# A change to a kernel

A Trainium2 kernel in raw Bass. Each change is traced through the code before it is run; then its result is given, and at the end why.

## The inputs

From the reference program:

~~~python
D_MODEL = 1024
BATCH = 1
SEQ = 2048
DEPTH = 2
GRID_W = 64
CTX_LEN = 256
D_MIX = 1024
FOUR_GROUPS = 4
FOUR_DIM = 64
D_FOUR = FOUR_GROUPS * FOUR_DIM
NA_HEADS = 6
NA_HEAD_DIM = 64
D_NA = NA_HEADS * NA_HEAD_DIM
NA_KH = 8
NA_KW = 16
GLA_HEADS = 4
GLA_DK = 48
GLA_DV = 96
D_GLA_K = GLA_HEADS * GLA_DK
D_GLA_V = GLA_HEADS * GLA_DV
GLA_RANK = 16
GLA_TAU = 16.0
GLA_CHUNK = 64
ROPE_BASE = 10000.0
EPS = 1e-6
IN_SIZES = (D_FOUR, D_FOUR, D_NA, D_NA, D_NA, D_NA, D_GLA_K, D_GLA_K, D_GLA_V, D_GLA_V, GLA_RANK, GLA_RANK)
D_IN = sum(IN_SIZES)
IN_SPLITS = tuple(int(s) for s in np.cumsum(IN_SIZES)[:-1])
_first_inputs = first_inputs
_narrow_inputs = first_inputs
DEPTH_2 = 1
N_HEADS = 8
HEAD_DIM = 64
ATTN_WIDTH = N_HEADS * HEAD_DIM
DILATIONS = ((128, 1), (512, 4), (2048, 16))
BLK = 128
ROPE_THETA = 10000.0
GMLP_GROUPS = 4
GMLP_WIDTH = D_MODEL // 2
GMLP_GROUP_DIM = GMLP_WIDTH // GMLP_GROUPS
CHUNK = 128
IN_COLS = 4 * ATTN_WIDTH + 3 * GMLP_WIDTH
def setup_inputs(seed=0):
    out = dict(first_inputs(seed))
    for name, value in second_inputs(seed + 1).items():
        if name != "x":
            out[name + "_2"] = value
    return out
def setup_inputs(seed=0):
    import zlib
    import numpy as np
    out = dict(_drawn_inputs(seed))
    spreads = {}
    factors = {'ctx': 3.016,
     'q_norm_2': 8.0,
     'k_norm_2': 8.0,
     'ln_v_g_2': 5.587,
     'ln_v_b_2': 6.109,
     'b_spatial_2': 2.918,
     'g_ple_2': 2.861,
     'b_ple_gate_2': 2.991}
    for name, (base, spread) in spreads.items():
        noise = np.random.default_rng([zlib.crc32(name.encode()), seed]).standard_normal(out[name].shape)
        drawn = base * np.exp(spread * noise) if base else spread * noise
        out[name] = __import__('jax').numpy.asarray(drawn.astype(out[name].dtype))
    for name, factor in factors.items():
        out[name] = (out[name] * factor).astype(out[name].dtype)
    return out
~~~

## The kernel

This version passes the check below. Parts that the changes do not touch are left out, as marked.

~~~python
import math
import numpy as np
import concourse.bass as bass
from concourse import mybir
from contextlib import contextmanager
F32 = mybir.dt.float32
F32R = mybir.dt.float32r
I32 = mybir.dt.int32
ALU = mybir.AluOpType
ACT = mybir.ActivationFunctionType
AX = mybir.AxisListType
D = 1024
KC = D // 128
LX, LC = 2048, 256
LT = LX + LC
NT = LT // 128
NX = LX // 128
DEPTH = 2
EPS = 1e-6
D_FOUR, D_NA, D_GK, D_GV = 256, 384, 192, 384
NA_H, NA_D = 6, 64
GRID = 64
ROWS = LX // GRID
KH, KW = 8, 16
GH, GDK, GDV, RANK, CH = 4, 48, 96, 16, 64
# ... lines 26 to 28 left out
HB, HD = 8, 64
WB = 3584
N1, N2 = 128, 16
ORW = 512 + 2 * HB
NEGBIG = -1e30
LOWEST = -3e38
HIGHEST = 3e38
class Phase:
    def __init__(self, nc, name):
        self.nc, self.name = nc, name
    def sb(self, name, shape, dt=F32):
        return self.nc.alloc_sbuf_tensor(f"{self.name}_{name}", list(shape), dt)
    def ps(self, name, shape=(128, 512)):
        return self.nc.alloc_psum_tensor(f"{self.name}_{name}", list(shape), F32)
    def sem(self, name):
        return self.nc.alloc_semaphore(f"{self.name}_{name}")
class Split:
    def __init__(self, alloc, name, shape):
        self.hi, self.lo = alloc(f"{name}_hi", shape, F32R), alloc(f"{name}_lo", shape, F32R)
# ... lines 48 to 58 left out
def bcast_rows(row_ap, n, parts=128):
    return row_ap.rearrange("(a n) -> a n", a=1).to_broadcast([parts, n])
class FirstTokens:
    def __init__(self, P, nc, area, src, eps, stored=None):
        self.nc, self.eps, self.stored = nc, eps, stored
        self.xb = [x.rearrange("p (t d) -> p t d", t=2) for x in (area[:, 0:2 * D], area[:, 2 * D:4 * D])]
        self.ss = P.sb("ss", [128, 2, 4])
        self.x_in = [P.sem(f"x_in{j}") for j in range(3)]
        self.ss_ok, self.xn_ok = P.sem("ss_ok"), P.sem("xn_ok")
        self.src = src
# ... lines 69 to 81 left out
        nc, ss = self.nc, self.ss
# ... lines 83 to 100 left out
        c_in, b_in, z_ok, bz_ok, c_ok, rows_ok, cols_ok, mm_ok = [P.sem(s) for s in (
            "c_in", "b_in", "z_ok", "bz_ok", "c_ok", "rows_ok", "cols_ok", "mm_ok")]
# ... lines 103 to 117 left out
            def _(pool):
                nc.gpsimd.memset(cw[:, :, :], 0.0).then_inc(z_ok, 1)
                nc.gpsimd.memset(brow[:, :], 0.0).then_inc(bz_ok, 1)
            @block.scalar
            def _(act):
                act.wait_ge(c_in, 16)
                act.activation(cs[:, :, :], cs[:, :, :], ACT.Silu)
                act.drain()
                act.wait_ge(z_ok, 1)
                act.activation(cw[:, :, 0:2], cs[:, :, :], ACT.Copy).then_inc(c_ok, 1)
                for h in range(2):
                    tokens.squares(act, h, sq)
# ... lines 130 to 154 left out
                    nc.vector.scalar_tensor_tensor(by_half(keep["scale"][:, :, s]), cols[:, 2:4, :, s], 1.0, by_half(nw[:, :]), ALU.add, ALU.mult)
# ... lines 156 to 164 left out
    def __init__(self, P, nc, io, tables, chunks):
        self.nc, self.io, self.chunks = nc, io, chunks
        self.cs, self.sn = tables[:, 0:LX], tables[:, LX:2 * LX]
        self.perm = P.sb("perm", [128, 128])
        (self.perm_in, self.table_in, self.rot_mm, self.rot_ok) = [P.sem(n) for n in (
            "perm_in", "table_in", "rot_mm", "rot_ok")]
        self.rank_out = [P.sem(f"rank_out{j}") for j in range(2)]
# ... lines 172 to 204 left out
        self.nc, self.io, self.keep = nc, io, keep
        self.start, self.period = 26, 4
        self.chunks = [(0, 2 * D), (0, 2 * D + 512), (1, 2 * D), (1, 2 * D + 512)] + [(1, n * 512) for n in range(4)]
# ... lines 208 to 218 left out
        self.cols, self.rows = self.sums[:, 0:512], self.sums[:, 512:1024]
# ... lines 220 to 223 left out
        io, D2 = self.io, 2 * D
# ... lines 225 to 227 left out
        for j, (l, c0) in enumerate(self.chunks):
# ... lines 229 to 310 left out
            nc.vector.tensor_tensor(self.keep["scale"][:, :, s], self.cols[:, 16 + s:32:2], bc[:, KC:2 * KC], ALU.add)
        dve.drain()
        for s in range(2):
            nc.vector.scalar_tensor_tensor(self.keep["scale"][:, :, s], self.keep["scale"][:, :, s], 1.0, self.nw[:, :], ALU.add, ALU.mult)
class TokenTurn:
    def __init__(self, P, nc, io, hT, ident, scale, area, stored):
        self.stored = stored
        self.nc, self.io, self.hT, self.ident, self.scale = nc, io, hT, ident, scale
        self.NH = LX // 256
        self.xb = [area[:, 2 * D * j:2 * D * (j + 1)].rearrange("p (t d) -> p t d", t=2) for j in range(2)]
        self.tm = [area[:, 4 * D + 512 * j:4 * D + 512 * (j + 1)].rearrange("p (k t) -> p k t", k=2) for j in range(3)]
        self.tp = [P.ps(f"ntp{b}") for b in range(2)]
        self.x_in = [P.sem(f"x_in{j}") for j in range(2)]
        (self.tp_ok, self.tp_dve, self.tp_act, self.first_ok, self.hi_dve, self.hi_act, self.lo_ok) = [P.sem(n) for n in (
            "tp_ok", "tp_dve", "tp_act", "first_ok", "hi_dve", "hi_act", "lo_ok")]
# ... lines 326 to 334 left out
        rows = self.io["z2"][256 * h:256 * (h + 1), D:2 * D].rearrange("(t p) d -> p t d", p=128)
# ... lines 336 to 355 left out
        for kk in (0, 2):
# ... lines 357 to 371 left out
        for kk in (1, 3):
# ... lines 373 to 380 left out
        for kk in (1, 2, 3):
# ... lines 382 to 391 left out
def norm_project_cm(P, nc, tokens, hT, ident, scale_of, shift_of, normed, ahead, w, dst, ends, area, rotation, mod=None):
# ... lines 393 to 600 left out
class FirstChunk:
    def __init__(self, P, src, width):
        self.raw = P.sb("traw", [128, KC, 512])
        self.w_in = P.sem("tw_in")
        self.src, self.width = src, width
    def load(self, sp):
        sp.dma_start(self.raw[:, :, 0:self.width], self.src).then_inc(self.w_in, 16)
class DecaySums:
    def __init__(self, P, nc, l, io, tiles):
        self.nc, self.l, self.io = nc, l, io
        self.z, self.wa, self.ba = P.sb("dz", [128, 512]), P.sb("dwa", [128, 128]), P.sb("dba", [128, 4])
        self.start, self.g, self.s = P.sb("dstart", [128, 512]), P.sb("dg", [128, 512]), P.sb("ds", [128, 512])
        self.bank = [P.ps(f"dbank{j}") for j in range(4)]
        (self.c_in, self.z_in, self.g_mm, self.g_ev, self.ln_ok, self.b_ok, self.b_out) = [P.sem(n) for n in (
            "dc_in", "dz_in", "dg_mm", "dg_ev", "dln_ok", "db_ok", "db_out")]
        self.at = {sum(tiles[:c]) + 3 * j + 1: 5 * c + j for c in range(4) for j in range(5)}
# ... lines 617 to 626 left out
        l, io = self.l, self.io
# ... lines 628 to 660 left out
        act.activation(s, s, ACT.Exp, scale=-1.0)
        act.drain()
        act.activation(s, s, ACT.Ln, bias=1.0).then_inc(self.ln_ok, 1)
# ... lines 664 to 675 left out
def project_tm(P, nc, hT, first, w, dst, widths, funcs, tiles, heads=None, spatial=None, decays=None, turn=None):
    n_chunks, width = len(funcs), max(widths)
# ... lines 678 to 685 left out
    units = {n: u for u, n in enumerate(at[c] + t for c in range(n_chunks) if funcs[c] is None for t in range(tiles[c]))}
    mm_ok, ev = [P.sem(s) for s in ("tmm_ok", "tev")]
    with nc.Block() as block:
# ... lines 689 to 812 left out
        def _(act):
            if turn:
                turn.act(act, 0)
            for c in range(n_chunks):
                for t in range(tiles[c]):
# ... lines 818 to 823 left out
                    if n in units:
                        heads.act(act, units[n], acc[n % 3])
# ... lines 826 to 828 left out
                    act.activation(zo[n % 3][:, 0:widths[c]], acc[n % 3][:, 0:widths[c]], funcs[c]).then_inc(ev, 1)
                    if decays and n in decays.at:
# ... lines 831 to 885 stand in the diff
        wf = P.sb("wf", [128, 2, 256])
        w2 = P.sb("w2", [128, 2, 512])
        fx = P.sb("fx", [128, 2, LT])
        d1 = P.sb("d1", [128, N2, 3, 128])
        d2 = P.sb("d2", [128, 2, 128])
        dc = P.sb("dc", [128, 2, 2, 256])
        ab = P.sb("ab", [128, N2 + 2, 512])
        yo = [P.sb(f"yo{j}", [128, 512]) for j in range(4)]
        fo = [P.sb(f"fo{j}", [128, 256]) for j in range(3)]
        acc = [P.ps(f"acc{b}") for b in range(6)]
        fx_in, w_in, d1_in, d2_in, w2_mm, w2_ok, ab_mm, ab_dve, ab_act, y_mm, y_ev, o_mm, o_ev = [P.sem(s) for s in (
# ... lines 897 to 900 left out
        o_out = [P.sem(f"o_out{j}") for j in range(3)]
        NAB = N2 if na.last else N2 + 2
        LF = LX if na.last else LT
        yrows = io["four_y"].rearrange("(p t) c -> p t c", t=N2)
        NO = 16 if na.last else 16 + 2
        with nc.Block() as block:
            @block.sync
            def _(sp):
                sp.dma_start(dch[:, :, :, :], io["dft_ch"]).then_inc(w_in, 16)
                sp.dma_start(wf[:, :, :], io["w_four"][l:l + 1, :, :, :].rearrange("a p k n -> p (a k) n")).then_inc(w_in, 16)
                sp.dma_start(fx[:, :, 0:LF], io["zcm"][0:2, :, 0:LF].rearrange("c p t -> p c t")).then_inc(fx_in, 16)
                sp.dma_start(d1[:, :, :, :], io["dft_1"]).then_inc(d1_in, 16)
# ... lines 913 to 924 stand in the diff
                for j in range(4):
                    sp.dma_start(ab[:, 4 * j:4 * j + 4, :],
                                 io["four_y"][j * 512:(j + 1) * 512, :].rearrange("(a p) c -> p a c", p=128)).then_inc(yi_in[j], 16)
            @block.gpsimd
            def _(pool):
                na.clear(nc, pool)
                na.scale(nc, pool)
                for n in range(NO):
                    pool.wait_ge(o_ev, n + 1)
                    if n < 16:
                        dst = io["mix"][0:LX, 0:256].rearrange("(a b c) d -> b a c d", a=16, b=16)[n, :, :, :]
                        pool.dma_start(dst, fo[n % 3][:, :]).then_inc(o_out[n % 3], 16)
                    else:
                        pool.dma_start(io["mix"][LX + (n - 16) * 128:LX + (n - 15) * 128, 0:256],
                                       fo[n % 3][:, :]).then_inc(o_out[n % 3], 16)
                for j in range(3):
                    pool.wait_ge(o_out[j], 16 * ((NO + 2 - j) // 3))
            @block.tensor
            def _(pe):
# ... lines 944 to 971 left out
                for n in range(NO):
                    if n >= 2:
                        pe.wait_ge(o_ev, n - 1)
# ... lines 975 to 987 left out
            def _(dve):
# ... lines 989 to 995 left out
                for n in range(NO):
                    dve.wait_ge(o_mm, n + 1)
                    if n >= 3:
                        dve.wait_ge(o_out[n % 3], 16 * (n // 3))
                    nc.vector.tensor_copy(fo[n % 3][:, :], acc[n % 2][:, 0:256]).then_inc(o_ev, 1)
            @block.scalar
            def _(act):
                for t in range(1, NAB, 2):
                    act.wait_ge(ab_mm, t + 1)
                    act.activation(ab[:, t, :], acc[3][:, :], ACT.Copy).then_inc(ab_act, 1)
                for t in range(N2):
                    act.wait_ge(y_mm, t + 1)
                    if t >= 4:
                        act.wait_ge(y_out[t % 4], 16 * (t // 4))
# ... lines 1010 to 1019 stand in the diff
        o = [P.sb(f"o{j}", [128, D_NA]) for j in range(2)]
# ... lines 1021 to 1073 stand in the diff
                    pe.wait_ge(e_ok, n + 1)
                    ks = key_tiles(i)
# ... lines 1076 to 1087 stand in the diff
                def values(p):
                    i, c = units[2 * p][0], p % NPT
                    pe.wait_ge(ta_ev, 2 * p + 2)
# ... lines 1091 to 1101 stand in the diff
                    i, c = units[2 * p][0], p % NPT
                    pe.wait_ge(ot_ev, p + 1)
                    if c == 0 and i >= 1:
# ... lines 1105 to 1110 stand in the diff
                        score_pair(p + 1)
                    if p < NP:
                        transposes(2 * p)
# ... lines 1114 to 1121 stand in the diff
                        transposes(2 * p + 1)
            @block.vector
# ... lines 1124 to 1153 stand in the diff
                    dve.wait_ge(back_mm, NPT * (i + 1))
                    dve.wait_ge(e_ok, NA_H * (i + 1))
                    if i >= 2:
                        dve.wait_ge(o_out[i % 2], 16 * (i // 2))
                    nc.vector.reciprocal(rd[:, i % 2, :], st[:, i % 2, :, 3])
                    dve.drain()
# ... lines 1160 to 1168 stand in the diff
                for n in range(NU + 4):
                    if n + 2 < NU:
# ... lines 1171 to 1175 left out
                    if n >= NA_H and (n - 4) % NA_H == NA_H - 1:
                        out((n - 4) // NA_H)
            @block.scalar
# ... lines 1179 to 1185 stand in the diff
                    m = st[:, i % 2, h, :]
                    act.activation(s_sb[n % 3][:, 0:w], s_sb[n % 3][:, 0:w], ACT.Exp, scale=-1.0, bias=m[:, 1:2],
                                   accum_out=m[:, 3:4]).then_inc(e_ok, 1)
                def values_out(p):
                    act.wait_ge(pv_mm, p + 1)
                    if p >= 2:
                        act.wait_ge(back_mm, p - 1)
                    act.activation(ot[p % 2][:, :], otp[:, 0:128], ACT.Copy).then_inc(ot_ev, 1)
                exps(0)
                for n in range(NU):
# ... lines 1196 to 1199 left out
                    if n % 2 and n >= 2:
                        values_out(n // 2 - 1)
# ... lines 1202 to 1212 stand in the diff
    NO = NX if last_layer else NT
    LQ = LX if last_layer else LT
    fwd = list(range(LX // CH, NCH)) + list(range(LX // CH))
    order = [fwd, list(range(NCH - 1, LX // CH - 1, -1)) + list(range(LX // CH - 1, -1, -1))]
    KG = (NT + 3) // 4
    with phase(nc, f"gla{l}") as P:
        mask = P.sb("mask", [128, 2, CH], I32)
        ls = pre.ls
        q, k = P.sb("q", [128, LT]), P.sb("k", [128, LT])
# ... lines 1222 to 1240 left out
        tiles = linear_tiles(l)
# ... lines 1242 to 1247 left out
        q_in, k_in, v_in = P.sem("q_in"), P.sem("k_in"), P.sem("v_in")
        o_out = [P.sem(f"o_out{j}") for j in range(2)]
        def group(g):
            return range(4 * g, min(4 * g + 4, NT))
        with nc.Block() as block:
            @block.sync
            def _(sp):
                sp.dma_start(v[:, :, :], io["ztm"][:, 1024 + D_NA:TM].rearrange("(t p) c -> p t c", p=128)).then_inc(v_in, 16)
# ... lines 1256 to 1277 left out
            def _(pe):
# ... lines 1279 to 1326 left out
                def inside(g):
# ... lines 1328 to 1437 left out
            def _(pool):
                for j in range(2 * KC):
                    wo.low(nc, pool, j)
# ... lines 1441 to 1483 left out
class LinearInputs:
    W = 256
    def __init__(self, P, nc):
        self.nc = nc
        self.sums_in = [P.sem(f"sums{d}_in") for d in range(2)]
        self.keys_in, self.queries_in, self.exp_ok, self.ls_ok = P.sem("keys_in"), P.sem("queries_in"), P.sem("exp_ok"), P.sem("ls_ok")
    def place(self, P, LQ):
        self.LQ = LQ
        self.rows, self.eb, self.ls = self.behind(P)
# ... lines 1493 to 1528 left out
def linear_tiles(l):
    tiles = [n for j in range(NX // 2) for n in (NX // 2 - 1 - j, NX // 2 + j)]
# ... lines 1531 to 1534 left out
class OutputWeights:
    def __init__(self, P, nc, l, pre):
# ... lines 1537 to 1549 left out
        _, k, c = key
# ... lines 1551 to 1570 left out
class TokenStores:
    def __init__(self, nc, l, nxb):
        self.n = NX if l == DEPTH - 1 else NT
        self.seq = output_tiles(l)
        self.xo = [nc.alloc_semaphore(f"tok{l}_xo{j}") for j in range(nxb)]
        self.xno = [nc.alloc_semaphore(f"tok{l}_xno{j}") for j in range(2)]
        self.last = nc.alloc_semaphore(f"tok{l}_last")
# ... lines 1578 to 1584 left out
        for j, sem in enumerate(self.xo):
# ... lines 1586 to 1593 left out
    seq = output_tiles(l)
# ... lines 1595 to 1603 left out
        ss = P.sb("ss", [128, 2, 2, GH])
# ... lines 1605 to 1614 left out
        gate_in, ss_ok, sr_ok, m_ok, t_mm, t_dve, t_act, y_mm, y_ok, x_ok = [P.sem(s) for s in (
            "gate_in", "ss_ok", "sr_ok", "m_ok", "t_mm", "t_dve", "t_act", "y_mm", "y_ok", "x_ok")]
# ... lines 1617 to 1802 left out
        self.nc, self.io, self.keep = nc, io, keep
# ... lines 1804 to 1807 left out
        rows = lambda j: area[:, 512 * j:512 * (j + 1)].rearrange("p (h d) -> p h d", d=HD)
# ... lines 1809 to 1813 left out
        self.ss = P.sb("ss", [128, 2, 2, HB])
# ... lines 1815 to 1818 left out
        io = self.io
        for dst, src in ((self.pos_i[:, :], io["positions"]), (self.inv[:, :], bcast_rows(io["inv_freq"], 32)),
                         (self.wqk[:, 0, :], bcast_rows(io["q_norm"], HD)), (self.wqk[:, 1, :], bcast_rows(io["k_norm"], HD))):
# ... lines 1822 to 1841 left out
        for w, (turn, add) in enumerate(((0.25, math.pi / 2), (0.0, 0.0))):
# ... lines 1843 to 1909 left out
    def __init__(self, P, nc, io, keep, area):
        self.nc, self.io, self.keep = nc, io, keep
        self.g, self.b = area[:, 5120:5632], P.sb("lb", [128, 512])
        self.bn = P.sb("bn", [128, 6])
        self.mv = P.sb("mv", [128, 2, 4])
        self.cst_in, self.sd_ok, self.sr_ok, self.v_ok = [P.sem(s) for s in ("ln_in", "sd_ok", "ln_sr", "v_ok")]
# ... lines 1916 to 1942 left out
    def __init__(self, P):
        self.wo = Split(P.sb, "wo", [128, KC, D])
        self.raw_in = [P.sem(f"raw_in{j}") for j in range(2)]
        self.hi_ok, self.lo_ok, self.plain_in = P.sem("hi_ok"), P.sem("lo_ok"), P.sem("plain_in")
        self.ws, self.tril, self.bs = P.sb("ws", [128, 4, 128]), P.sb("tril", [128, 128]), P.sb("bs", [128, 4])
        self.spatial_in = P.sem("spatial_in")
        self.sto = [P.sem(f"sto{j}") for j in range(3)]
# ... lines 1950 to 1960 left out
        self.rows = P.sb("rows", [128, KC + 2, D])
        self.rows_in = [P.sem(f"rows_in{k}") for k in range(KC + 2)]
        self.ss = P.sb("hss", [128, 2, NX])
    def load_gate(self, sp, io, k):
        src = io["w_ple_gate"][k * 128:(k + 1) * 128, :] if k < KC else io["w_ple_proj"][(k - KC) * 128:(k - KC + 1) * 128, :]
# ... lines 1966 to 1971 left out
def branch_phase(nc, io, keep, fw):
# ... lines 1973 to 1981 left out
    with phase(nc, "br") as P:
# ... lines 1983 to 1989 left out
        s_sb = [P.sb(f"s{j}", [128, 2, 2, 256]) for j in range(2)]
        pt = [P.sb(f"pt{j}", [128, 2, 4, 128]) for j in range(2)]
# ... lines 1992 to 1994 left out
        T = [P.ps(f"T{a}") for a in range(2)]
        O, OT = P.ps("O"), P.ps("OT")
        (band_in, s_mm, m_ok, e_ok, x_mm, x_ev, pv_mm, ot_ev, back_mm, o_ev) = [P.sem(n) for n in (
            "band_in", "s_mm", "m_ok", "e_ok", "x_mm", "x_ev", "pv_mm", "ot_ev", "back_mm", "o_ev")]
# ... lines 1999 to 2012 left out
        def queries(h, p, n):
            _, r, c, b = blocks[n]
            return qT[64 * h:64 * h + 64, p, c + r * 128 * b:c + r * (128 * (b + 1) - 1) + 1:r]
# ... lines 2016 to 2027 left out
                def load_v(n):
                    if n >= 5:
                        sp.wait_ge(pv_mm, 2 * (n - 3))
                    sp.dma_start(vp[n % 5][:, :], value_rows(n)).then_inc(lv[n % 5], 16)
# ... lines 2032 to 2128 left out
            def _(pool):
                for k in range(KC):
                    fw.split(nc, pool, raw, k)
# ... lines 2132 to 2207 left out
def mixed_phase(nc, io, keep, fw):
    with phase(nc, "mo") as P:
# ... lines 2210 to 2220 left out
        TD, TE, SG = P.ps("TD"), P.ps("TE"), P.ps("SG")
# ... lines 2222 to 2227 left out
        rows = lambda t: slice(t * 128, (t + 1) * 128)
# ... lines 2229 to 2395 left out
def last_phase(nc, io, keep, fw):
    with phase(nc, "fin") as P:
# ... lines 2398 to 2405 left out
        wl = P.sb("wl", [128, 4, D], F32R)
        accG = [P.ps(f"accG{i}") for i in range(2)]
        accP = [P.ps(f"accP{i}") for i in range(2)]
        TD, TE, TP = P.ps("TD"), P.ps("TE"), P.ps("TP")
# ... lines 2410 to 2417 left out
        rows = lambda t: slice(t * 128, (t + 1) * 128)
# ... lines 2419 to 2436 left out
            def _(pool):
                for k in range(1, KC + 2, 2):
                    pool.wait_ge(w_hi, k + 1)
                    nc.gpsimd.tensor_tensor(lo(k), fw.rows[:, k, :], hi(k).bitcast(F32), ALU.subtract).then_inc(w_pool, 1)
                for t in range(NX):
                    pool.wait_ge(out_ok, t + 1)
                    pool.dma_start(io["out"][0, rows(t), :], h[t % 4][:, :]).then_inc(out[t % 4], 16)
                for j in range(4):
                    pool.wait_ge(out[j], 16 * (NX // 4))
# ... lines 2446 to 2585 left out
def first_layer(nc, l, io, keep, before, stored):
    last = l == DEPTH - 1
    xin = (lambda g: io["x"] if g < 4 else io["ctx"]) if l == 0 else (lambda g: io["z2"][0:LX, D:2 * D] if g < 4 else io["z2"][0:LC, 2 * D:3 * D])
    with phase(nc, f"tw{l}") as W:
# ... lines 2590 to 2594 left out
        with nc.cleanup_on_exit():
# ... lines 2596 to 2605 left out
            with phase(nc, f"tm{l}") as P:
                tiles = [NX if last else NT] * 2 + [NT] * 2
# ... lines 2608 to 2610 left out
    with phase(nc, f"pre{l}") as Q:
        pre = LinearInputs(Q, nc)
        with phase(nc, f"nain{l}") as P:
            na = Neighbourhood(P, last)
# ... lines 2615 to 2621 left out
def program(nc, io):
    keep = {
        "ident": nc.alloc_sbuf_tensor("ident", [128, 128], F32),
        "eps": nc.alloc_sbuf_tensor("eps", [128, 1], F32),
        "cs": nc.alloc_sbuf_tensor("cs", [128, KC, 2], F32),
        "shift": nc.alloc_sbuf_tensor("shift", [128, KC, 2], F32),
        "scale": nc.alloc_sbuf_tensor("scale", [128, KC, 2], F32),
        "g_in": nc.alloc_sbuf_tensor("g_in", [128, KC], F32),
# ... lines 2630 to 2634 left out
            def _(sp):
                sp.dma_start(keep["ident"][:, :], io["ident"]).then_inc(ident_in, 16)
                sp.dma_start(keep["g_in"][:, :], io["g_in_T"]).then_inc(g_in, 16)
                sp.wait_ge(ident_in, 16)
                sp.wait_ge(g_in, 16)
            @block.vector
            def _(dve):
                nc.vector.memset(keep["eps"][:, :], EPS).then_inc(eps_ok, 1)
                dve.wait_ge(eps_ok, 1)
    stored = None
    for l in range(DEPTH):
        before, stored = stored, TokenStores(nc, l, 7 if l == DEPTH - 1 else 5)
        first_layer(nc, l, io, keep, before, stored)
    second_block(nc, io, keep, stored)
def laid_out(a):
# ... lines 2650 to 2653 left out
    fx, fg, nq, nk, nv, ng, gq, gk, gv, gg, zf, zb = (w[:, :, at[i]:at[i + 1]] for i in range(12))
# ... lines 2655 to 2661 left out
    def chunks(t, m):
        L = t.shape[0]
        return np.ascontiguousarray(t.reshape(L, KC, 128, -1, m).transpose(0, 3, 2, 1, 4).reshape(-1, 128, KC, m))
# ... lines 2665 to 2691 left out
def shape_tables():
    f8, f4 = np.float64, np.float32
# ... lines 2694 to 2712 left out
    rows, cols = (pos // GRID).astype(f4), (pos % GRID).astype(f4)
# ... lines 2714 to 2723 left out
    t["rope_cs"] = np.stack([cs, sn], 1).astype(f4)
    t["rope_perm"] = perm.astype(f4)
    t["chunk_start"] = np.tile((np.arange(LT) % CH != 0).astype(f4), (128, 1))
# ... lines 2727 to 2736 stand in the diff
    t["tril"] = np.tril(np.ones((128, 128), f4)).T.copy()
    return t
def build(nc, arrays, debug=()):
# ... lines 2740 to 2746 stand in the diff
    program(nc, io)
def kernel(**inputs):
# ... lines 2749 to 2752 left out
    build(nc, arrays)
    r = run_bass_kernel_spmd(nc, [{f"in_{n}": v for n, v in arrays.items()}], core_ids=[0])
    return r.results[0]["out_0"]
~~~

## The check

Each version is built for the chip and then run in the instruction-level simulator with its race detector on. The run must end, and the outputs must be finite and agree with the reference within bounds. A version can fail by a data race, a semaphore race, a deadlock, NaN or inf, wrong values, a read of memory that it has not written, or a refusal by the build. The simulator fills memory that was never written with NaN and refuses most reads of bytes that still belong to an earlier tile.

## Change 1, to the kernel above

~~~diff
--- before.py
+++ after.py
@@ -831,55 +831,83 @@
                         decays.act(act, decays.at[n])
                     if spatial and c == n_chunks - 1:
                         spatial.act(act, t)
+QR, QC = 8, 16
+PADR = 98
+class KeyWindow:
+    def __init__(self, r0, c0):
+        self.r0, self.c0 = r0, c0
+        rows = range(min(max(r0 - KH // 2, 0), ROWS - KH), min(max(r0 + QR - 1 - KH // 2, 0), ROWS - KH) + KH)
+        self.m0 = min(max(c0 - KW // 2, 0), GRID - 24)
+        self.nc = 31 if 0 < c0 < GRID - QC else 24
+        inner = 0 < r0 < ROWS - QR
+        self.k0, self.nr = rows[0], len(rows)
+        self.step = 5 if inner and self.nc == 24 else 4
+        if inner:
+            self.nr = -(-self.nr // self.step) * self.step
+        self.parts = [min(self.step, self.nr - x) for x in range(0, self.nr, self.step)]
+        self.width = self.nr * self.nc
+        self.kind = (0 if r0 == 0 else 1 if inner else 2, 0 if c0 == 0 else 2 if c0 == GRID - QC else 1)
+    def chunks(self):
+        return [(self.k0 + self.step * j, n, n * self.nc) for j, n in enumerate(self.parts)]
+    def query_rows(self, rows):
+        return rows[0:LX].rearrange("(r c) d -> r c d", c=GRID)[self.r0:self.r0 + QR, self.c0:self.c0 + QC, :]
+def key_windows():
+    all_ = [KeyWindow(r, c) for r in range(0, ROWS, QR) for c in range(0, GRID, QC)]
+    seq = [(1, 1), (1, 0), (1, 2), (0, 1), (2, 1), (0, 0), (0, 2), (2, 0), (2, 2)]
+    return seq, sorted(all_, key=lambda w: seq.index(w.kind))
 class Neighbourhood:
     def __init__(self, P, last):
         self.last = last
+        self.kinds, self.windows = key_windows()
         self.q = P.sb("q", [128, 3, LX if last else LT])
         self.kk = P.sb("k", [128, 3, LT])
-        self.t2 = P.sb("t2", [128, NA_H, 15, GRID])
-        self.ti = P.sb("ti", [128, NA_H, 9 * GRID + LC])
-        self.cmask = P.sb("cmask", [128, GRID])
-        self.pad = P.sb("pad", [90, 128])
-        self.q_in, self.k_in, self.pad_ok, self.pad_in, self.pad_out, self.t_in, self.z_ok = [P.sem(s) for s in (
-            "q_in", "k_in", "pad_ok", "pad_in", "pad_out", "t_in", "tz_ok")]
+        self.near = P.sb("near", [128, NA_H, 16, 32])
+        self.table = [P.sb("tab0", [128, NA_H, 512 + LC])]
+        self.mask = [P.sb("mask0", [128, 496])]
+        self.pad = P.sb("pad", [PADR, 48])
+        self.q_in, self.k_in, self.pad_ok, self.pad_in, self.pad_out, self.near_in, self.q_ok, self.zero_ok = [P.sem(s) for s in (
+            "q_in", "k_in", "pad_ok", "pad_in", "pad_out", "near_in", "q_ok", "zero_ok")]
+        self.mask_in = [P.sem(f"mask_in{j}") for j in range(2)]
+        self.table_ok = P.sem("table_ok")
     def load_bias(self, eng, l, io):
-        eng.dma_start(self.cmask[:, :], io["col_mask"]).then_inc(self.pad_in, 16)
         eng.wait_ge(self.pad_ok, 1)
-        eng.dma_start(self.pad[:, 48:79], io["rpb"][l:l + 1, :, :, :].rearrange("a h r c -> (a h r) c")).then_inc(self.pad_in, 16)
-        eng.wait_ge(self.pad_in, 32)
-        eng.dma_start(io["rpb_pad"], self.pad[:, None, :].to_broadcast([90, 64, 128])).then_inc(self.pad_out, 16)
+        eng.dma_start(self.pad[4:94, 8:39], io["rpb"][l:l + 1, :, :, :].rearrange("a h r c -> (a h r) c")).then_inc(self.pad_in, 16)
+        eng.wait_ge(self.pad_in, 16)
+        eng.dma_start(io["rpb_pad"], self.pad[:, None, :].to_broadcast([PADR, QC, 48])).then_inc(self.pad_out, 16)
+    def load_mask(self, eng, io, y):
+        w = self.width(y)
+        eng.dma_start(self.mask[y % 2][:, 0:w], io["na_mask"][y, :, 0:w]).then_inc(self.mask_in[y % 2], 16)
     def load_tokens(self, eng, io):
         eng.dma_start(self.q[:, :, :], io["zcm"][2:5, :, 0:LX if self.last else LT].rearrange("c p t -> p c t")).then_inc(self.q_in, 16)
         eng.dma_start(self.kk[:, :, :], io["zcm"][5:8, :, :].rearrange("c p t -> p c t")).then_inc(self.k_in, 16)
-    def load_diagonals(self, eng, io, n):
-        s, h = n // NA_H, n % NA_H
-        if n == 0:
+    def load_near(self, eng, io, r):
+        if r == 0:
             eng.wait_ge(self.pad_out, 16)
-        base = io["rpb_pad"][h * 15:h * 15 + 15 - s, 0, 0:GRID]
-        diag = bass.AP(base.tensor, base.offset + 63, [[127, 64], [64 * 128, 15 - s], [1, GRID]])
-        eng.dma_start(self.t2[64 * s:64 * s + 64, h, s:15, :], diag).then_inc(self.t_in, 16)
+        base = io["rpb_pad"][7 - r:8 - r, 0, 15:16]
+        for h in range(NA_H):
+            src = bass.AP(base.tensor, base.offset + h * 15 * QC * 48, [[47, QC], [QC * 48, 16], [1, 32]])
+            eng.dma_start(self.near[QC * r:QC * (r + 1), h, :, :], src).then_inc(self.near_in, 16)
     def clear(self, nc, pool):
         nc.gpsimd.memset(self.pad[:, :], 0.0).then_inc(self.pad_ok, 1)
-        pool.wait_ge(self.pad_ok, 1)
-        nc.gpsimd.memset(self.t2[64:128, :, 0, :], 0.0).then_inc(self.z_ok, 1)
     def scale(self, nc, pool):
-        pool.wait_ge(self.z_ok, 1)
         pool.wait_ge(self.q_in, 16)
         for c in range(3):
-            nc.gpsimd.tensor_scalar(self.q[:, c, :], self.q[:, c, :], NA_D ** -0.5, None, ALU.mult)
+            nc.gpsimd.tensor_scalar(self.q[:, c, :], self.q[:, c, :], NA_D ** -0.5, None, ALU.mult).then_inc(self.q_ok, 1)
+    def width(self, y):
+        return next(w for w in self.windows if w.kind == self.kinds[y]).width
+    def build(self, eng, y):
+        w = next(w for w in self.windows if w.kind == self.kinds[y])
+        eng.wait_ge(self.mask_in[y % 2], 16 * (y // 2 + 1))
+        a, b = w.k0 - w.r0 + 4, w.m0 - w.c0 + 8
+        for h in range(NA_H):
+            grid = lambda x: x.rearrange("p (r c) -> p r c", c=w.nc)
+            last = eng.tensor_tensor(grid(self.table[y % 2][:, h, 512 - w.width:512]), self.near[:, h, a:a + w.nr, b:b + w.nc],
+                                     grid(self.mask[y % 2][:, 0:w.width]), ALU.add)
+        last.then_inc(self.table_ok, 1)
     def bias(self, nc, dve):
-        t2, ti = self.t2, self.ti
-        dve.wait_ge(self.t_in, 16 * 12)
-        dve.wait_ge(self.z_ok, 1)
-        dve.wait_ge(self.pad_in, 32)
-        nc.vector.tensor_tensor(t2[:, :, :, :].rearrange("p h r c -> p (h r) c"), t2[:, :, :, :].rearrange("p h r c -> p (h r) c"),
-                                self.cmask[:, None, :].to_broadcast([128, NA_H * 15, GRID]), ALU.add)
-        dve.drain()
-        nc.vector.tensor_copy(ti[:, :, 0:9 * GRID], t2[:, :, 3:12, :].rearrange("p h r c -> p h (r c)"))
-        dve.drain()
-        nc.vector.memset(ti[:, :, 9 * GRID:], 0.0)
-        nc.vector.memset(ti[0:64, :, 8 * GRID:9 * GRID], NEGBIG)
-        nc.vector.memset(ti[64:128, :, 0:GRID], NEGBIG)
+        nc.vector.memset(self.table[0][:, :, 512:512 + LC], 0.0)
+        dve.wait_ge(self.near_in, 16 * NA_H * QR)
+        self.build(nc.vector, 0)
 def fourier_phase(nc, l, io, keep, na):
     with phase(nc, f"four{l}") as P:
         dch = P.sb("dch", [128, 2, 2, 256])
@@ -913,12 +941,13 @@
                 sp.dma_start(d2[:, :, :], io["dft_2"]).then_inc(d2_in, 16)
                 sp.dma_start(dc[:, :, :, :], io["dft_ctx"]).then_inc(d2_in, 16)
                 na.load_bias(sp, l, io)
+                na.load_mask(sp, io, 0)
                 na.load_tokens(sp, io)
                 for t in range(N2):
                     sp.wait_ge(y_ev, t + 1)
                     sp.dma_start(yrows[:, t, :], yo[t % 4][:, :]).then_inc(y_out[t % 4], 16)
-                    if t < 2 * NA_H:
-                        na.load_diagonals(sp, io, t)
+                    if t < QR:
+                        na.load_near(sp, io, t)
                 for j in range(4):
                     sp.wait_ge(y_out[j], 16 * (N2 // 4))
                 sp.wait_ge(y_mm, N2)
@@ -1010,10 +1039,13 @@
                     act.activation(yo[t % 4][:, :], acc[4 + t % 2][:, :], ACT.Copy).then_inc(y_ev, 1)
 def neighbourhood_phase(nc, l, io, keep, na, pre):
     with phase(nc, f"na{l}") as P:
-        q, kk, t2, ti = na.q, na.kk, na.t2, na.ti
-        v = P.sb("v", [128, NT, D_NA])
-        s_sb = [P.sb(f"s{j}", [128, 832]) for j in range(3)]
-        pt = [P.sb(f"pt{j}", [128, 2, 7, 128]) for j in range(2)]
+        q, kk = na.q, na.kk
+        na.table.append(P.sb("tab1", [128, NA_H, 512 + LC]))
+        na.mask.append(P.sb("mask1", [128, 496]))
+        v = [P.sb(f"v{j}", [128, 4, D_NA]) for j in range(2)]
+        vc = P.sb("vc", [128, LC // 128, D_NA])
+        s_sb = [P.sb(f"s{j}", [128, 496 + LC]) for j in range(3)]
+        pt = [P.sb(f"pt{j}", [128, 2, 6, 128]) for j in range(2)]
         ot = [P.sb(f"ot{j}", [128, 128]) for j in range(2)]
         st = P.sb("st", [128, 2, NA_H, 4])
         rd = P.sb("rd", [128, 2, NA_H])
@@ -1021,53 +1053,87 @@
         sp_ps = [P.ps(f"sp{j}", (128, 1024)) for j in range(2)]
         tpa, tpb = P.ps("tpa"), P.ps("tpb")
         ops, otp = P.ps("ops"), P.ps("otp")
-        (v_in, s_mm, m_ok, e_ok, ta_mm, tb_mm, ta_ev, tb_ev, pv_mm, ot_ev, back_mm, pz_ok, o_ev) = [P.sem(s) for s in (
-            "v_in", "s_mm", "m_ok", "e_ok", "ta_mm", "tb_mm", "ta_ev", "tb_ev", "pv_mm", "ot_ev", "back_mm", "pz_ok", "o_ev")]
+        (vc_in, s_mm, m_ok, e_ok, ta_mm, tb_mm, ta_ev, tb_ev, pv_mm, ot_ev, back_mm, o_ev) = [P.sem(s) for s in (
+            "vc_in", "s_mm", "m_ok", "e_ok", "ta_mm", "tb_mm", "ta_ev", "tb_ev", "pv_mm", "ot_ev", "back_mm", "o_ev")]
         o_out = [P.sem(f"o_out{j}") for j in range(2)]
-        tiles = []
-        for i in range(ROWS // 2):
-            w0 = min(max(2 * i - 4, 0), ROWS - KH)
-            inner = 2 <= i < ROWS // 2 - 2
-            tiles.append((128 * i, w0, 9 if inner else 8, w0 - 2 * i + 7, inner))
-        for i in range(0 if na.last else LC // 128):
-            tiles.append((LX + 128 * i, 0, 0, 0, False))
+        v_in = [P.sem(f"v_in{j}") for j in range(2)]
+        windows = na.windows
+        NWIN = len(windows)
+        tiles = windows + [None] * (0 if na.last else LC // 128)
         units = [(i, h) for i in range(len(tiles)) for h in range(NA_H)]
         NU = len(units)
         NP = NU // 2
         NPT = NA_H // 2
         first = 4 * NA_H
+        kind_of = [na.kinds.index(w.kind) for w in windows]
+        first_tile = [kind_of.index(y) for y in range(len(na.kinds))]
+        v_loaded = [sum(len(w.parts) for w in windows[i % 2:i + 1:2]) for i in range(NWIN)]
+        def width(i):
+            return tiles[i].width if tiles[i] else 0
         def key_tiles(i):
-            _, w0, nr, _, _ = tiles[i]
-            wl = nr * GRID
-            out = [(0, j, 128, j * 128, w0 // 2 + j) for j in range(wl // 128)]
-            out += [(1, j, 128, wl + j * 128, NX + j) for j in range(2)]
-            if wl % 128:
-                out.append((1, 2, 64, wl - 64, w0 // 2 + wl // 128))
-            return out
+            out, c0 = [], 0
+            if tiles[i]:
+                for j, (_, _, nk) in enumerate(tiles[i].chunks()):
+                    out.append((0, j, nk, c0))
+                    c0 += nk
+            return out + [(1, j, 128, c0 + j * 128) for j in range(LC // 128)]
         with nc.Block() as block:
             @block.sync
             def _(sp):
-                sp.dma_start(v[:, :, :], io["ztm"][:, 1024:1024 + D_NA].rearrange("(t p) c -> p t c", p=128)).then_inc(v_in, 16)
-                for i, t in enumerate(tiles):
+                def load_v(i):
+                    w = windows[i]
+                    if i >= 2:
+                        sp.wait_ge(pv_mm, NPT * (i - 1))
+                    for j, (r, n, nk) in enumerate(w.chunks()):
+                        src = io["ztm"][0:LX, 1024:1024 + D_NA].rearrange("(r c) d -> r c d", c=GRID)[r:r + n, w.m0:w.m0 + w.nc, :]
+                        sp.dma_start(v[i % 2][0:nk, j, :], src).then_inc(v_in[i % 2], 16)
+                def load_mask(y):
+                    if y >= 2:
+                        sp.wait_ge(na.table_ok, y - 1)
+                    na.load_mask(sp, io, y)
+                load_v(0)
+                sp.dma_start(vc[:, :, :], io["ztm"][LX:LT, 1024:1024 + D_NA].rearrange("(t p) c -> p t c", p=128)).then_inc(vc_in, 16)
+                load_mask(1)
+                load_v(1)
+                for i, w in enumerate(tiles):
                     if i == 2:
                         pre.load(sp, io)
+                    for y in range(2, len(na.kinds)):
+                        if i == max(first_tile[y - 1] - 1, 0):
+                            load_mask(y)
                     sp.wait_ge(o_ev, i + 1)
-                    sp.dma_start(io["mix"][t[0]:t[0] + 128, 256:640], o[i % 2][:, :]).then_inc(o_out[i % 2], 16)
+                    dst = w.query_rows(io["mix"][:, 256:640]) if w else io["mix"][LX + (i - NWIN) * 128:LX + (i - NWIN + 1) * 128, 256:640]
+                    sp.dma_start(dst, o[i % 2][:, :]).then_inc(o_out[i % 2], 16)
+                    if i + 2 < NWIN:
+                        load_v(i + 2)
                 for j in range(2):
                     sp.wait_ge(o_out[j], 16 * (len(tiles) // 2))
+            @block.gpsimd
+            def _(pool):
+                nc.gpsimd.memset(na.table[1][:, :, 512:512 + LC], 0.0).then_inc(na.zero_ok, 1)
+                for y in range(1, len(na.kinds)):
+                    if y >= 2:
+                        pool.wait_ge(m_ok, NA_H * first_tile[y - 1])
+                    na.build(nc.gpsimd, y)
             @block.tensor
             def _(pe):
                 def score_pair(p):
                     i, c = units[2 * p][0], units[2 * p][1] // 2
-                    tok, w0, nr, _, _ = tiles[i]
+                    w = tiles[i]
                     if p >= 1:
                         pe.wait_ge(m_ok, 2 * p)
-                    wl = nr * GRID
-                    spans = [(a, min(a + 512, wl), w0 * GRID + a) for a in range(0, wl, 512)] + [(wl, wl + 256, LX)]
-                    for a, b, k0 in spans:
-                        for h in range(2):
-                            last = nc.tensor.matmul(sp_ps[h][:, a:b], q[64 * h:64 * h + 64, c, tok:tok + 128],
-                                                    kk[64 * h:64 * h + 64, c, k0:k0 + b - a], start=True, stop=True)
+                    on_grid = lambda x: x.rearrange("p (r c) -> p r c", c=GRID)
+                    for h in range(2):
+                        d = slice(64 * h, 64 * h + 64)
+                        if w:
+                            qs = on_grid(q[d, c, 0:LX])[:, w.r0:w.r0 + QR, w.c0:w.c0 + QC]
+                            ks = on_grid(kk[d, c, 0:LX])[:, w.k0:w.k0 + w.nr, w.m0:w.m0 + w.nc]
+                            nc.tensor.matmul(sp_ps[h][:, 512 - w.width:512], qs, ks, start=True, stop=True)
+                    for h in range(2):
+                        d = slice(64 * h, 64 * h + 64)
+                        t0 = LX + 128 * (i - NWIN)
+                        qs = on_grid(q[d, c, 0:LX])[:, w.r0:w.r0 + QR, w.c0:w.c0 + QC] if w else q[d, c, t0:t0 + 128]
+                        last = nc.tensor.matmul(sp_ps[h][:, 512:512 + LC], qs, kk[d, c, LX:LT], start=True, stop=True)
                     last.then_inc(s_mm, 1)
                 def transposes(n):
                     i, h = units[n]
@@ -1076,12 +1142,12 @@
                     if n >= 1:
                         pe.wait_ge(ta_ev, n)
                     local = [x for x in ks if x[0] == 0]
-                    for _, j, nk, c0, _ in local:
+                    for _, j, nk, c0 in local:
                         last = nc.tensor.transpose(tpa[0:nk, j * 128:(j + 1) * 128], s_sb[n % 3][:, c0:c0 + nk], keep["ident"][:, :])
                     (last if local else pe.drain()).then_inc(ta_mm, 1)
                     if n >= 1:
                         pe.wait_ge(tb_ev, n)
-                    for bk, j, nk, c0, _ in ks:
+                    for bk, j, nk, c0 in ks:
                         if bk == 1:
                             last = nc.tensor.transpose(tpb[0:nk, j * 128:(j + 1) * 128], s_sb[n % 3][:, c0:c0 + nk], keep["ident"][:, :])
                     last.then_inc(tb_mm, 1)
@@ -1091,11 +1157,14 @@
                     pe.wait_ge(tb_ev, 2 * p + 2)
                     if p >= 1:
                         pe.wait_ge(ot_ev, p)
+                    if c == 0 and i < NWIN:
+                        pe.wait_ge(v_in[i % 2], 16 * v_loaded[i])
                     ks = key_tiles(i)
-                    for m, (bk, j, _, _, vt) in enumerate(ks):
+                    for m, (bk, j, nk, _) in enumerate(ks):
+                        vs = vc if bk else v[i % 2]
                         for h in range(2):
                             last = nc.tensor.matmul(otp[64 * h:64 * h + 64, 0:128],
-                                                    v[:, vt, (2 * c + h) * 64:(2 * c + h + 1) * 64], pt[p % 2][:, h, 4 * bk + j, :],
+                                                    vs[0:nk, j, (2 * c + h) * 64:(2 * c + h + 1) * 64], pt[p % 2][0:nk, h, 4 * bk + j, :],
                                                     start=(m == 0), stop=(m == len(ks) - 1), skip_group_check=True)
                     last.then_inc(pv_mm, 1)
                 def back(p):
@@ -1105,6 +1174,7 @@
                         pe.wait_ge(o_ev, i)
                     nc.tensor.transpose(ops[:, c * 128:(c + 1) * 128], ot[p % 2][:, :], keep["ident"][:, :]).then_inc(back_mm, 1)
                 pe.wait_ge(na.k_in, 16)
+                pe.wait_ge(na.q_ok, 3)
                 score_pair(0)
                 for p in range(NP + 2):
                     if p + 1 < NP:
@@ -1114,8 +1184,7 @@
                     if p >= 2:
                         back(p - 2)
                     if p == 1:
-                        pe.wait_ge(v_in, 16)
-                        pe.wait_ge(pz_ok, 1)
+                        pe.wait_ge(vc_in, 16)
                     if 1 <= p <= NP:
                         values(p - 1)
                     if p < NP:
@@ -1124,30 +1193,30 @@
             def _(dve):
                 def softmax_max(n):
                     i, h = units[n]
-                    _, _, nr, b0, inner = tiles[i]
-                    wl = nr * GRID
+                    wl = width(i)
                     dve.wait_ge(s_mm, n // 2 + 1)
                     if n >= 3:
                         dve.wait_ge(tb_mm, n - 2)
                     ps, ss, m = sp_ps[h % 2], s_sb[n % 3], st[:, i % 2, h, :]
-                    if inner:
-                        nc.vector.tensor_tensor_reduce(out=ss[:, 0:wl + 256], in0=ps[:, 0:wl + 256], in1=ti[:, h, :], scale=-1.0,
-                                                       scalar=HIGHEST, op0=ALU.add, op1=ALU.min, accum_out=m[:, 1:2]).then_inc(m_ok, 1)
+                    if wl:
+                        y = kind_of[i]
+                        if h == 0 and first_tile[y] == i:
+                            dve.wait_ge(na.table_ok, y + 1)
+                            if y == 1:
+                                dve.wait_ge(na.zero_ok, 1)
+                        nc.vector.tensor_tensor_reduce(out=ss[:, 0:wl + LC], in0=ps[:, 512 - wl:512 + LC], in1=na.table[y % 2][:, h, 512 - wl:512 + LC],
+                                                       scale=-1.0, scalar=HIGHEST, op0=ALU.add, op1=ALU.min, accum_out=m[:, 1:2]).then_inc(m_ok, 1)
                         return
-                    if nr:
-                        bias = t2[:, h, b0:b0 + nr, :].rearrange("p r c -> p (r c)")
-                        nc.vector.tensor_tensor_reduce(out=ss[:, 0:wl], in0=ps[:, 0:wl], in1=bias, scale=-1.0, scalar=HIGHEST,
-                                                       op0=ALU.add, op1=ALU.min, accum_out=m[:, 0:1])
-                        dve.drain()
-                    nc.vector.tensor_scalar(ss[:, wl:wl + 256], ps[:, wl:wl + 256], -1.0, m[:, 0:1] if nr else HIGHEST,
-                                            ALU.mult, ALU.min, accum_out=m[:, 1:2]).then_inc(m_ok, 1)
+                    nc.vector.tensor_scalar(ss[:, 0:LC], ps[:, 512:512 + LC], -1.0, HIGHEST, ALU.mult, ALU.min, accum_out=m[:, 1:2]).then_inc(m_ok, 1)
                 def probs_out(n):
                     i, h = units[n]
                     dve.wait_ge(ta_mm, n + 1)
                     if n >= 4:
                         dve.wait_ge(pv_mm, n // 2 - 1)
-                    if tiles[i][2]:
-                        nc.vector.tensor_copy(pt[n // 2 % 2][:, n % 2, 0:4, :], tpa[:, :].rearrange("p (a b) -> p a b", b=128)).then_inc(ta_ev, 1)
+                    if tiles[i]:
+                        nk, nj = tiles[i].step * tiles[i].nc, len(tiles[i].parts)
+                        nc.vector.tensor_copy(pt[n // 2 % 2][0:nk, n % 2, 0:nj, :],
+                                              tpa[0:nk, 0:128 * nj].rearrange("p (a b) -> p a b", b=128)).then_inc(ta_ev, 1)
                     else:
                         dve.drain().then_inc(ta_ev, 1)
                 def out(i):
@@ -1160,9 +1229,6 @@
                     nc.vector.tensor_tensor(o[i % 2][:, :].rearrange("p (h d) -> p h d", d=64),
                                             ops[:, 0:D_NA].rearrange("p (h d) -> p h d", d=64),
                                             rd[:, i % 2, :, None].to_broadcast([128, NA_H, 64]), ALU.mult).then_inc(o_ev, 1)
-                for j in range(2):
-                    last = nc.vector.memset(pt[j][64:128, :, 6, :], 0.0)
-                last.then_inc(pz_ok, 1)
                 nc.vector.memset(pre.ls[:, :], math.log(GDK ** -0.5)).then_inc(pre.ls_ok, 1)
                 softmax_max(0)
                 softmax_max(1)
@@ -1179,7 +1245,7 @@
             def _(act):
                 def exps(n):
                     i, h = units[n]
-                    w = tiles[i][2] * GRID + 256
+                    w = width(i) + LC
                     act.wait_ge(m_ok, n + 1)
                     if h == 0 and i >= 2:
                         act.wait_ge(o_ev, i - 1)
@@ -1202,11 +1268,7 @@
                     act.wait_ge(tb_mm, n + 1)
                     if n >= 4:
                         act.wait_ge(pv_mm, n // 2 - 1)
-                    ks = key_tiles(units[n][0])
-                    last = act.activation(pt[n // 2 % 2][:, n % 2, 4:6, :], tpb[:, 0:256].rearrange("p (a b) -> p a b", b=128), ACT.Copy)
-                    if ks[-1][2] == 64:
-                        last = act.activation(pt[n // 2 % 2][0:64, n % 2, 6, :], tpb[0:64, 256:384], ACT.Copy)
-                    last.then_inc(tb_ev, 1)
+                    act.activation(pt[n // 2 % 2][:, n % 2, 4:6, :], tpb[:, 0:256].rearrange("p (a b) -> p a b", b=128), ACT.Copy).then_inc(tb_ev, 1)
                 values_out(NP - 1)
 def gla_phase(nc, l, io, keep, wo, pre):
     last_layer = l == DEPTH - 1
@@ -2727,10 +2789,15 @@
     s_, t_ = np.arange(128)[:, None], np.arange(128)[None, :]
     same = (s_ // CH) == (t_ // CH)
     t["gla_mask"] = np.stack([same & (s_ <= t_), same & (s_ >= t_)], 1).astype(np.int32)
-    cq = np.arange(GRID)
-    st = np.clip(cq - KW // 2, 0, GRID - KW)
-    inside = (cq[None, :] >= st[:, None]) & (cq[None, :] < st[:, None] + KW)
-    t["col_mask"] = np.tile(np.where(inside, 0.0, NEGBIG).astype(f4), (2, 1))
+    kinds, windows = key_windows()
+    t["na_mask"] = np.zeros((len(kinds), 128, 496), f4)
+    for y, kind in enumerate(kinds):
+        w = next(w for w in windows if w.kind == kind)
+        qr, qc = w.r0 + np.repeat(np.arange(QR), QC)[:, None], w.c0 + np.tile(np.arange(QC), QR)[:, None]
+        kr, kc = w.k0 + np.repeat(np.arange(w.nr), w.nc)[None, :], w.m0 + np.tile(np.arange(w.nc), w.nr)[None, :]
+        rs, cs_ = np.clip(qr - KH // 2, 0, ROWS - KH), np.clip(qc - KW // 2, 0, GRID - KW)
+        inside = (kr >= rs) & (kr < rs + KH) & (kc >= cs_) & (kc < cs_ + KW)
+        t["na_mask"][y, :, 0:w.width] = np.where(inside, 0.0, NEGBIG)
     dist = (np.arange(128)[:, None] + 128) - np.arange(256)[None, :]
     t["band"] = np.where((dist >= 0) & (dist <= 128), 0.0, NEGBIG).astype(f4)
     t["inv_freq"] = np.exp(-math.log(10000.0) * np.arange(32, dtype=f4) / 32).astype(f4)
@@ -2740,7 +2807,7 @@
     io = {n: nc.dram_tensor(f"in_{n}", v.shape, mybir.dt.from_np(v.dtype), kind="ExternalInput").ap()
           for n, v in arrays.items()}
     scratch = {"xres": [LT, D], "gates": [2, D], "zcm": [CM, 128, LT], "ztm": [LT, TM], "mix": [LT, D],
-               "four_y": [N1 * N2, 512], "rpb_pad": [NA_H * 15, 64, 128], "z2": [LX, WB], "branch": [3, LX, ORW]}
+               "four_y": [N1 * N2, 512], "rpb_pad": [PADR, QC, 48], "z2": [LX, WB], "branch": [3, LX, ORW]}
     for n, s in scratch.items():
         io[n] = nc.dram_tensor(f"scr_{n}", s, F32, kind="ExternalOutput" if n in debug else "Internal").ap()
     io["out"] = nc.dram_tensor("out_0", [1, LX, D], F32, kind="ExternalOutput").ap()
~~~

### Trace

1. The hunks in order.
- `KeyWindow`, `key_windows`: new 8x16 query windows, replacing two-row tiles.
- `Neighbourhood`: `t2`, `ti`, `cmask` go. `near`, `tab0`, `mask0` and a `[98, 48]` `pad` come, with semaphores `near_in`, `q_ok`, `zero_ok`, `mask_in[0..1]`, `table_ok`.
- Fourier sync queue: `load_mask(0)`; `load_near` for t<8.
- Neighbourhood allocations: `tab1`, `mask1`, two `v` slots, `vc`, narrower `s`, `pt` with 6 blocks.
- Sync: `load_v`, `load_mask`, windowed store. A new gpsimd block builds tables 1 to 8.
- Tensor: windowed scores, `v_in` waits, partial K. Vector: one reduce per unit, partial copy of `tpa`; `pz_ok` goes. Scalar: widths only.
- Tables: `na_mask`; scratch `rpb_pad` becomes `[98, 16, 48]`.

2. Window geometry. r0=0: rows 0..10, nr=11. r0=8: k0=4, 15 rows. r0=16: k0=12, 15 rows. r0=24: k0=20, nr=12. c0=0: m0=0, nc=24. c0=16 or 32: m0=8 or 24, nc=31, last column 38 or 54. c0=48: m0=40, nc=24. Inner with nc=31 gives step 4, nr rounded to 16, last row 27 at most. Inner with nc=24 gives step 5, nr=15. Widths are 496, 360, 341, 264, 372, 288. The largest fits `s` at 496+256=752 and one 512-column bank. Chunk sizes peak at 124 and 120, within 128 partitions. The column need for c0=16 is starts 8..23 plus 15, so 38: covered.

3. Do windows of one kind share a table? For (1,1), `k0-r0` is -4 and `m0-c0` is -8 for all four, and neither row starts 4..19 nor column starts 8..39 are clipped. For the other kinds the only varying coordinate is likewise unclipped. Yes.

4. Bias indices. `base` is row 7-r, column 15; partition step 47 over rows of 48 gives column 15-c+b in pad row 7-r+15h+a. `rpb` sits at rows 4.., columns 8.., so the relative indices are 3-r+a and 7-c+b. With key row r0-4+a, key minus query plus 7 is a-r+3; with key column c0-8+b, plus 15, it is b-c+7. Both agree. The largest pad row is 7+75+15=97 of 98, the largest column 46 of 48. Entries outside a head's 15 rows are another head's finite values or the memset zeros, and `na_mask` adds -1e30 there. `build` slices: a=4, nr=11 ends at 15; a=0, nr=16 ends at 16; b=8, nc=24 ends at 32. All inside `near`.

5. Is `near` complete before it is read? `clear` signals `pad_ok`, the load follows, `pad_in` 16 precedes the DRAM write, and `if r == 0: eng.wait_ge(self.pad_out, 16)` precedes the reads. There are 8x6=48 DMAs, and `dve.wait_ge(self.near_in, 16 * NA_H * QR)` is 768, the full sum. The Trainium skill's DMA page says that a partial count proves nothing; this is the full count. Mask 0 is awaited at 16.

6. Table rotation. Kinds have 4,2,2,2,2,1,1,1,1 windows, so `first_tile` is 0,4,6,8,10,12,13,14,15. Pool builds y=2 into table 0 after `m_ok` 24, when tiles 0..3 have finished reading it. y=3 waits 36, after tiles 4 and 5. y=8 waits 84, covering tile 13, the user of table 0 for y=6. DVE waits `table_ok >= y + 1` at each first tile, and `zero_ok` at y=1 for the constant tail of `tab1`. DVE increments `table_ok` once in the Fourier block and Pool does so later; the block boundary separates them, whose code is not printed, but `q` and the old tables crossed the same boundary.

7. Pool's `last.then_inc` covers six instructions. The GPSIMD page says consecutive Pool instructions are no barrier between cores. Each core still does its share in order, and completion needs all eight, so the last instruction's increment covers the earlier five. No instruction reads another core's partitions. None of its operands is in PSUM.

8. Mask rotation. Mask y is sent at i=3,5,7,9,11,12,13 for y=2..8, after `table_ok >= y-1`, meaning table y-2 has consumed that slot. The counts on `mask_in[y%2]` are 16*(y//2+1), which no later DMA can help meet, since it is issued only after that build.

9. Can these waits close a cycle? DVE takes `softmax_max(6T)` at n=6T-2, and `out(i)` at n=6i+9, so when it stops for tile T, outputs up to T-2 are out and `o_ev` is T-1. For y=8, T=15: mask 8 needs `o_ev` 13 and has 14; Pool needs `m_ok` 84 and has 90. For y=7, T=14: needs 12, has 13. For y=1, the mask is sent before the loop. No cycle.

10. V slots. `load_v(i)` waits `pv_mm >= 3*(i-1)`, so tile i-2 is done with its slot. PE waits `16*v_loaded[i]`, the sum over same-parity windows. Window 0 has 4 parts: 64. Window 2: 128. Window 14, kind (2,0), comes after the earlier even windows, and the sum includes its own 3 parts. PE needs tile i at its p=3i+1; `out(i-2)` needs `back(3i-4)` at p=3i-2, which is earlier. No hang. `vc` is awaited at p==1 before the first `values`.

11. Partial chunks. For nr=11 the third chunk has 93 or 72 rows, yet DVE copies `tpa[0:nk, 0:128*nj]` with nk 124 or 96. Are rows 93..123 unwritten? The order puts (1,1) first, and its four chunks write rows 0..123 of all four blocks at unit 0. The extra rows are stale values in the same tile. The matmul reads `pt[p % 2][0:nk, ...]` with the chunk's own nk, so they enter nothing. The removed zeroing of block 6 has no reader left, and its `pz_ok` wait went too. (1,0) copies 120 rows of 3 blocks, all written.

12. Scores. Local results end at column 512, context at 512..767: each in one bank. Between the two row groups the targets are `sp_ps[0]` and `sp_ps[1]`, different banks, which meets the PSUM page's warning on row tiles. `m_ok` 2p guards reuse. DVE reads 512-wl..767, all written. Stationary `[64, 8, 16]` holds 128 columns and moving `[64, nr, nc]` holds w.width; dim 0 remains the partition. Whether the builder wants equal ranks with a flat output is not printed; element counts agree. `q_ok` 3 now orders the scaling.

13. Store: `query_rows` gives `[8, 16, 384]` for `o` `[128, 384]`, row major like the queries; 16 windows cover all 2048 rows. Context tiles go to LX+(i-16)*128. Final `o_out` counts are 8 or 9 per slot.

14. Space. Long-lived tables: from 43776 to 32896 bytes. Phase tiles: 51968 to 57088. The net is 5760 bytes less. PSUM stays at 4+4 banks.

15. Nothing printed fails. The riskiest access is the wide `tpa` copy, closed by `seq = [(1, 1), ...` writing 124 rows of four blocks first, together with the `[0:nk]` reads. Remaining doubt lies in the builder's acceptance of 3-D matmul operands and in unseen lines. The forecast is a pass.

Verdict before the run: it passes the check (chance of passing: 82 in 100).

### Result

The version was refused by the build.

~~~text
AssertionError: matmul: the stationary operand (lhsT) lowers to [[6912, 64], [64, 8], [1, 16]], which must be a [K, M] pattern with exactly one free dimension (got 3 dims including the partition dim); slice or rearrange lhsT so its free dims merge (the compiler back end: "RHS AP can only have one free dimension")
  line 2679, in first_layer: neighbourhood_phase(nc, l, io, keep, na, pre)
  line 1118, in neighbourhood_phase: @block.tensor
  line 1178, in _: score_pair(0)
  line 1131, in score_pair: nc.tensor.matmul(sp_ps[h][:, 512 - w.width:512], qs, ks, start=True, stop=True)
~~~

## Trying a fix

Step 12 doubted that the build takes a flat output beside 3-D operands, but not the stationary one. In the message, 6912 is 3 * LT, the partition step of `q`; `[64, 8]` and `[1, 16]` are the eight grid rows and sixteen columns of a window in `qs`. These two dims cannot merge, because a window row holds 16 elements and the next starts 64 on. The change set this off by cutting 8x16 windows where the old tiles took 128 consecutive tokens. The context matmul reuses the same `qs` for windows, so it has the same fault. `ks` is the moving operand, which the message does not name. A repair can keep each window's queries contiguous in `q`. Loading one 16-column strip of all 32 rows after another does it without another tile: window (r0, c0) then begins at c0 * ROWS + r0 * QC.

~~~diff
--- before.py
+++ after.py
@@ -879,5 +879,11 @@
         eng.dma_start(self.mask[y % 2][:, 0:w], io["na_mask"][y, :, 0:w]).then_inc(self.mask_in[y % 2], 16)
     def load_tokens(self, eng, io):
-        eng.dma_start(self.q[:, :, :], io["zcm"][2:5, :, 0:LX if self.last else LT].rearrange("c p t -> p c t")).then_inc(self.q_in, 16)
+        for c in range(3):
+            grid = io["zcm"][2 + c, :, 0:LX].rearrange("p (r w) -> p r w", w=GRID)
+            for c0 in range(0, GRID, QC):
+                dst = self.q[:, c, c0 * ROWS:(c0 + QC) * ROWS].rearrange("p (r w) -> p r w", w=QC)
+                eng.dma_start(dst, grid[:, :, c0:c0 + QC]).then_inc(self.q_in, 16)
+        if not self.last:
+            eng.dma_start(self.q[:, :, LX:LT], io["zcm"][2:5, :, LX:LT].rearrange("c p t -> p c t")).then_inc(self.q_in, 16)
         eng.dma_start(self.kk[:, :, :], io["zcm"][5:8, :, :].rearrange("c p t -> p c t")).then_inc(self.k_in, 16)
     def load_near(self, eng, io, r):
@@ -891,5 +897,5 @@
         nc.gpsimd.memset(self.pad[:, :], 0.0).then_inc(self.pad_ok, 1)
     def scale(self, nc, pool):
-        pool.wait_ge(self.q_in, 16)
+        pool.wait_ge(self.q_in, 16 * (3 * (GRID // QC) + (0 if self.last else 1)))
         for c in range(3):
             nc.gpsimd.tensor_scalar(self.q[:, c, :], self.q[:, c, :], NA_D ** -0.5, None, ALU.mult).then_inc(self.q_ok, 1)
@@ -1124,14 +1130,14 @@
                         pe.wait_ge(m_ok, 2 * p)
                     on_grid = lambda x: x.rearrange("p (r c) -> p r c", c=GRID)
+                    t0 = w.c0 * ROWS + w.r0 * QC if w else LX + 128 * (i - NWIN)
                     for h in range(2):
                         d = slice(64 * h, 64 * h + 64)
                         if w:
-                            qs = on_grid(q[d, c, 0:LX])[:, w.r0:w.r0 + QR, w.c0:w.c0 + QC]
+                            qs = q[d, c, t0:t0 + 128]
                             ks = on_grid(kk[d, c, 0:LX])[:, w.k0:w.k0 + w.nr, w.m0:w.m0 + w.nc]
                             nc.tensor.matmul(sp_ps[h][:, 512 - w.width:512], qs, ks, start=True, stop=True)
                     for h in range(2):
                         d = slice(64 * h, 64 * h + 64)
-                        t0 = LX + 128 * (i - NWIN)
-                        qs = on_grid(q[d, c, 0:LX])[:, w.r0:w.r0 + QR, w.c0:w.c0 + QC] if w else q[d, c, t0:t0 + 128]
+                        qs = q[d, c, t0:t0 + 128]
                         last = nc.tensor.matmul(sp_ps[h][:, 512:512 + LC], qs, kk[d, c, LX:LT], start=True, stop=True)
                     last.then_inc(s_mm, 1)
~~~

Every stationary operand becomes 128 consecutive columns in the row-major order that masks and stores expect; the last window ends at 2048. Twelve strip loads, plus one for context in layer 0, raise `q_in` to 192 or 208, and Pool waits for that full sum. No memory is added. The new risk is an unprinted wait on `q_in`. Behind the first fault, the build may still object to the moving `ks` with a flat output. Both seem less likely than a pass. Chance of passing: 73 in 100.

The patched version passed the check.

The run confirms that the build takes the sliced `q` and that the strip order agrees with masks and stores; the patched version was not run on a chip. The patch cures the fault and keeps the windows. It gives up the single load of `q` for strips with 16-element runs. The forecast's "Every stationary operand becomes 128 consecutive columns" holds for the scores but not for every matmul: `values` takes 64. No printed place needs the same mend.

## Why change 1 failed

The deciding rule is in the build's own message: the stationary operand must be a [K, M] pattern with exactly one free dimension. Two free dims count as one only where the outer step equals the inner step times the inner count; here 16 x 1 = 16 is needed. Before the change, `tok:tok + 128` gave one contiguous free dim, so the rule was met whichever tile was scored. The moving operand `ks` keeps its two free dims in the patched version, so the limit met here is the stationary one's.

On a chip. The build refuses this version, so no program exists and nothing reaches a chip.

The trace in hindsight. Step 12 stopped short at "Stationary `[64, 8, 16]` holds 128 columns". The count is right, but the step tested only the product of the free sizes and the partition dim, then left a doubt about "equal ranks with a flat output". It treated both operands alike and did not ask whether the stationary one may have two free dims. Step 15's "Nothing printed fails" was false, because the printed `qs` is what the build refuses. Its doubt about "the builder's acceptance of 3-D matmul operands" does cover the refusal, but it did not single out the stationary operand. Step 1's "Scalar: widths only" is also false, without bearing on the refusal: the diff removes the scalar engine's copy of the 64-row block from `tpb` into block 6 of `pt` as well.

The printed code gave the numbers for a merge test: `on_grid` has row step `GRID` = 64 and the slice keeps `QC` = 16 columns. The Trainium skill's SBUF page takes later dims as element steps for operands in general; that supports "dim 0 remains the partition" and does not settle how many free dims the builder accepts for `lhsT`.

The patched version passed with `ks` and the flat output as they were, so the doubt about ranks was not the fault. The space sums in step 14 recount correctly: 43776 to 32896 bytes and 51968 to 57088, a net fall of 5760.

To carry over. When a change turns a matmul's stationary operand from a contiguous slice into a 2-D window, write out its lowered [step, count] pairs and check that the free dims merge into one (outer step equal to inner step times inner count). Check it apart from the moving operand, which in this kernel builds with two free dims.
